# A change to a kernel

A Trainium2 kernel in Tile. Each change is traced through the code before it is run; then its result is given, and at the end why.

## The inputs

From the reference program:

~~~python
D_MODEL = 1024
BATCH = 1
SEQ = 256
DEPTH = 2
RET_HEADS = 4
RET_DK = 128
RET_DV = 256
RET_QK = RET_HEADS * RET_DK
RET_V = RET_HEADS * RET_DV
RET_CHUNK = 128
ROPE_BASE = 10000.0
SB_HEADS = 8
SB_DH = 64
SB_W = SB_HEADS * SB_DH
SB_BLOCK = 128
FF = ((8 * D_MODEL + 3 * 256 - 1) // (3 * 256)) * 256
NORM_EPS = 1e-6
IN_SPLITS = (RET_QK, RET_QK, RET_V, RET_V, SB_W, SB_W, SB_W, D_MODEL, D_MODEL)
IN_COLS = sum(IN_SPLITS)
CHUNK = 64
Q_BLOCK = 128
HEAD_DIM = 64
ROPE_DIM = HEAD_DIM // 4
ROPE_THETA = 500000.0
RMS_EPS = 1e-6
A_HEADS = D_MODEL // (2 * HEAD_DIM)
A_WIDTH = A_HEADS * HEAD_DIM
B_HEADS = D_MODEL // (4 * HEAD_DIM)
B_QK_WIDTH = B_HEADS * 2 * HEAD_DIM
B_VDIM = 2 * HEAD_DIM
B_WIDTH = B_HEADS * B_VDIM
C_WIDTH = D_MODEL // 2
CONV_W = 3
D_HEADS = D_MODEL // (2 * HEAD_DIM)
D_WIDTH = D_HEADS * HEAD_DIM
D_LEFT_CHUNKS = 8
D_BAND = (D_LEFT_CHUNKS + 1) * CHUNK
REL_CLIP = 128
X_HEADS = 4
X_HEAD_DIM = D_MODEL // X_HEADS
N_MEM = 256
D_FF = 2816
def setup_inputs(seed=0):
    out = dict(first_inputs(seed))
    for name, value in second_inputs(seed + 1).items():
        if name != "x":
            out[name + "_2"] = value
    return out
def setup_inputs(seed=0):
    import zlib
    import numpy as np
    out = dict(_drawn_inputs(seed))
    spreads = {}
    factors = {'odd_qk_gains_2': 8.0, 'x_qk_gains_2': 6.222}
    for name, (base, spread) in spreads.items():
        noise = np.random.default_rng([zlib.crc32(name.encode()), seed]).standard_normal(out[name].shape)
        drawn = base * np.exp(spread * noise) if base else spread * noise
        out[name] = jnp.asarray(drawn.astype(out[name].dtype))
    for name, factor in factors.items():
        out[name] = (out[name] * factor).astype(out[name].dtype)
    return out
~~~

## The kernel

This version passes the check below. Parts that the changes do not touch are left out, as marked.

~~~python
import math
from contextlib import ExitStack
import numpy as np
import concourse.bass as bass
import concourse.tile as tile
from concourse import mybir
from concourse._compat import with_exitstack
F32 = mybir.dt.float32
F32R = mybir.dt.float32r
BF16 = mybir.dt.bfloat16
I32 = mybir.dt.int32
AF = mybir.ActivationFunctionType
# ... lines 13 to 15 left out
P = 128
D = 1024
S = 256
NT = S // P
KD = D // P
FF = 2816
KF = FF // P
# ... lines 23 to 37 left out
C_INV, C_COLS = 1280, 1288
# ... lines 39 to 72 left out
class Chunk:
    def __init__(self, w, k0, nk, c0, n, name):
        self.w, self.k0, self.nk, self.c0, self.n, self.name = w, k0, nk, c0, n, name
        self.raw, self.parts, self.left = None, [], 0
    def get(self, k):
        hk = self.nk // 2
        hi, lo = self.parts[k // hk]
        return hi[:, k % hk, :], lo[:, k % hk, :]
class Turned:
    def __init__(self, net, name):
        self.net, self.name, self.tiles = net, name, {}
    def group(self, g, n=4):
        if g not in self.tiles:
            self.tiles[g] = tuple(
                self.net.bp.tile([P, NT, n, P], F32R, tag="b4", name=f"{self.name}{g}{x}") for x in "HL"
            )
        return self.tiles[g]
    def put(self, src, t, g, n=4):
        hi, lo = self.group(g, n)
        self.net.blocks_T(src, f"{self.name}p{t}{g}", hi[:, t], lo[:, t])
    def lhs(self, t):
# ... lines 94 to 96 left out
class Unit:
    def __init__(self, chunk, t, emit):
        self.chunk, self.t, self.emit = chunk, t, emit
        self.before, self.mid, self.after = [], [], []
        chunk.left += 1
class Net:
    RAW, SUBS = 3, 8
    def __init__(self, ctx, tc, a):
# ... lines 105 to 107 left out
        self.wr = pool("wr", self.RAW)
        self.wh = pool("wh", self.SUBS)
        self.wl = pool("wl", self.SUBS)
# ... lines 111 to 113 left out
        self.sp = pool("sp", 6)
        self.acc = pool("acc", 4, space=PSUM)
        self.sd = pool("sd", 4, space=PSUM)
# ... lines 117 to 122 stand in the diff
        self.cst = self.cp.tile([P, C_COLS], F32, tag="cst", name="cst")
        self.ident = self.cst[:, C_ID:C_ID + P]
        self.ntri = self.cst[:, C_NTRI:C_NTRI + P]
        self.nones = self.cst[:, C_NONE:C_NONE + P]
        self.nj = self.cst[:, C_NJ:C_NJ + P]
        self.kmask = self.cst[:, C_KM:C_KM + 2 * P]
        self.cmask = self.cst[:, C_CM:C_CM + 2 * P]
        self.upper = self.cst[:, C_U:C_U + 2 * P]
        self.inv = self.cst[:, C_INV:C_INV + 8]
        self.half = self.cp.tile([P, 16], F32, tag="half", name="half")
        nc.vector.memset(self.half, -0.5)
# ... lines 134 to 142 stand in the diff
        return self.t2.tile(list(shape), dt, tag="t2", name=name)
    def small(self, name, n=16, dt=F32, tag="s16"):
        return self.sp.tile([P, n], dt, tag=tag, name=name)
    def bank(self, name, shape=(P, 512)):
        return self.sd.tile(list(shape), F32, tag="sd", name=name)
    def evac(self, out, in_):
        self.flip = (self.flip + 1) % 3
        if self.flip:
            self.nc.scalar.copy(out=out, in_=in_)
        else:
            self.nc.vector.tensor_copy(out=out, in_=in_)
    def split(self, src, hi, lo):
        nc = self.nc
        self.last_split = nc.scalar.copy(out=hi, in_=src)
        nc.vector.tensor_tensor(out=lo, in0=src, in1=hi.bitcast(F32), op=ALU.subtract)
    def pe_T(self, srcs, out):
        for i, s in enumerate(srcs):
            self.nc.tensor.transpose(out=out[:, i, :], in_=s, identity=self.ident)
    def blocks_T(self, src, name, hi, lo):
        n = hi.shape[1]
        pt = self.bank(name, (P, n, P))
        self.pe_T([src[:, i * P:(i + 1) * P] for i in range(n)], pt)
        self.split(pt, hi, lo)
# ... lines 166 to 172 left out
    def spawn(self, name, gen):
        self.sides.append((name, gen))
# ... lines 175 to 179 left out
                self.sides.remove(item)
    def need(self, *names):
        def run():
# ... lines 183 to 192 stand in the diff
                    out=c.raw,
# ... lines 194 to 216 stand in the diff
            while len(u.chunk.parts) < 2:
                self.prefetch(1)
            u.emit(u)
            for f in u.after:
                f()
# ... lines 222 to 231 stand in the diff
    @staticmethod
    def seq(nch, head, tail):
        head = min(head, nch)
        tail = min(tail, nch - head)
        return (
            [(c, t) for t in range(NT) for c in range(head)]
            + [(c, t) for c in range(head, nch - tail) for t in range(NT)]
            + [(c, t) for t in range(NT) for c in range(nch - tail, nch)]
        )
    def proj(self, lhs, w, K, groups, evac, name, head=0, tail=0):
        nc = self.nc
        chunks = []
        for gi, (c0, n) in enumerate(groups):
            nk = min(2048 // n // 2 * 2, K)
            while K % nk:
                nk -= 2
            chunks += [(gi, Chunk(w, k0, nk, c0, n, f"{name}w{gi}_{k0}")) for k0 in range(0, K, nk)]
        banks = {}
        def emit(u, gi):
            c, t = u.chunk, u.t
            pieces = [(j, min(512, c.n - j)) for j in range(0, c.n, 512)]
            if c.k0 == 0:
                banks[gi, t] = [
                    self.acc.tile([P, 512], F32, tag="acc", name=f"{name}b{gi}_{t}_{j}") for j, _ in pieces
                ]
            lh, ll = lhs(t)
            pbs = banks[gi, t]
            last = c.k0 + c.nk == K
            def mms(k, ps):
                rh, rl = c.get(k)
                kk = c.k0 + k
                for i, (l, r) in enumerate(((lh, rh), (lh, rl), (ll, rh))):
                    for j, m in ps:
                        nc.tensor.matmul(
                            pbs[j // 512][:, :m], l(kk), r[:, j:j + m],
                            start=(kk == 0 and i == 0), stop=(kk == K - 1 and i == 2),
                        )
            if last and len(pieces) > 1:
                steps = [[(k, [p]) for k in range(c.nk)] for p in pieces]
            else:
                ks = [(k, pieces) for k in range(c.nk)]
                steps = [ks[:c.nk // 2], ks[c.nk // 2:]]
            for x in steps[0]:
                mms(*x)
            for f in u.mid:
                f()
            for x in steps[1]:
                mms(*x)
            if last:
                evac(gi, t, banks.pop((gi, t)))
        return [
            Unit(chunks[c][1], t, lambda u, gi=chunks[c][0]: emit(u, gi))
            for c, t in self.seq(len(chunks), head, tail)
        ]
    def projB(self, rhs, w, groups, evac, name):
        nc = self.nc
        units = []
        for gi, c0 in enumerate(groups):
            ch = Chunk(w, 0, KD, c0, 2 * P, f"{name}w{gi}")
            box = {}
            def emit(u, gi=gi, ch=ch, box=box):
                j = u.t
                if j == 0:
                    box["b"] = self.acc.tile([P, 2, S], F32, tag="acc", name=f"{name}b{gi}")
                ob = box["b"][:, j, :]
                rh, rl = rhs()
                for k in range(KD):
                    if k == KD // 2:
                        for f in u.mid:
                            f()
                    wh, wl = ch.get(k)
                    js = slice(j * P, (j + 1) * P)
                    for i, (l, r) in enumerate(((wh, rh), (wh, rl), (wl, rh))):
                        nc.tensor.matmul(
                            ob, l[:, js], r(k), start=(k == 0 and i == 0), stop=(k == KD - 1 and i == 2)
                        )
                if j == 1:
                    evac(gi, box["b"])
            units += [Unit(ch, j, emit) for j in range(2)]
# ... lines 311 to 317 stand in the diff
        ss = self.small(f"{name}ss", 4, tag="nss")
        hn = self.b4(f"{name}n")
        for j in range(2):
            cs = slice(j * 512, (j + 1) * 512)
            yield j
            nc.scalar.activation(
                out=hn[:, cs], in_=src[:, cs], func=AF.Square, scale=1.0 / 32.0, accum_out=ss[:, j:j + 1]
# ... lines 325 to 328 left out
        self.norm_out = (hn, ss[:, 3:4])
    def norm_scale(self, src, hn, rs, gain):
        for j in range(2):
            cs = slice(j * 512, (j + 1) * 512)
# ... lines 333 to 341 stand in the diff
                if scale == 1.0:
                    nc.vector.tensor_tensor(out=hs, in0=pbs[j], in1=hs, op=ALU.add)
                else:
                    nc.vector.scalar_tensor_tensor(
                        out=hs, in0=pbs[j], scalar=scale, in1=hs, op0=ALU.mult, op1=ALU.add
                    )
                if not nxt:
                    nc.sync.dma_start(out=self.out[0, t * P:(t + 1) * P, j * 512:(j + 1) * 512], in_=hs)
# ... lines 350 to 357 stand in the diff
        groups, meta = [], []
        for c in range(0, FF, 512):
            n = min(512, FF - c)
            groups += [(c, n), (FF + c, n)]
            meta += [("g", c, n), ("u", c, n)]
        def evac(gi, t, pbs):
            kind, c, n = meta[gi]
            if kind == "g":
                sg[t] = self.tmp(f"{name}s{c}_{t}")
                nc.scalar.activation(out=sg[t][:, :n], in_=pbs[0][:, :n], func=AF.Silu)
                return
            s = sg.pop(t)
            nc.vector.tensor_tensor(out=s[:, :n], in0=pbs[0][:, :n], in1=s[:, :n], op=ALU.mult)
            def turn():
# ... lines 372 to 380 stand in the diff
        for t in range(NT):
            pt = self.bank(f"{name}p{t}", (P, 4, P))
            self.pe_T([srcs[t][:, i * P:(i + 1) * P] for i in range(4)], pt)
            self.evac(out[:, :, t * P:(t + 1) * P], pt)
# ... lines 385 to 391 left out
    def mixer1(self, l, box, nxt):
        nc, a = self.nc, self.a
        w = a["w_in"][l]
        nm = f"m{l}"
        st = {}
        def tables():
# ... lines 398 to 404 stand in the diff
                st[key] = make()
            return st[key]
        groups = [
# ... lines 408 to 410 left out
        def evac(gi, t, pbs):
            pb = pbs[0]
            if gi < 2:
                sqk = get(("sqk", t), lambda: self.b4(f"{nm}sqk{t}"))
                if gi == 0:
                    nc.scalar.activation(out=sqk[:, 0:512], in_=pb, func=AF.Copy, scale=0.125)
                else:
                    nc.vector.tensor_copy(out=sqk[:, 512:1024], in_=pb)
            elif gi == 2:
                nc.scalar.copy(out=get(("sv", t), lambda: self.tmp(f"{nm}sv{t}")), in_=pb)
                if t == 1:
                    self.spawn("stick", stick())
            elif gi < 5:
                rope(gi - 3, t, pb)
                if gi == 4 and t == 1:
                    self.spawn("ropeT", rope_T())
            elif gi < 7:
                rv = get(("rv", t), lambda: self.b4(f"{nm}rv{t}"))
                nc.scalar.copy(out=rv[:, (gi - 5) * 512:(gi - 4) * 512], in_=pb)
            elif gi < 9:
                rg = get(("rg", t), lambda: self.b4(f"{nm}rg{t}"))
                nc.scalar.activation(out=rg[:, (gi - 7) * 512:(gi - 6) * 512], in_=pb, func=AF.Silu)
                if gi == 8 and t == 1:
                    self.spawn("ret", ret())
            else:
# ... lines 436 to 438 left out
                nc.scalar.activation(out=gt, in_=pb, func=AF.Tanh, scale=0.5)
        def rope(which, t, pb):
            tab = st["tab"][t]
            rqk = get(("rqk", t), lambda: self.b4(f"{nm}rqk{t}"))
            o = rqk[:, which * 512:(which + 1) * 512]
            x = pb.rearrange("p (h two d) -> p h two d", two=2, d=64)
            m = self.tmp(f"{nm}rm{which}_{t}")
            m4 = m.rearrange("p (h two d) -> p h two d", two=2, d=64)
            nc.vector.tensor_tensor(
                out=o.rearrange("p (h c) -> p h c", c=128), in0=pb.rearrange("p (h c) -> p h c", c=128),
                in1=tab[:, 768:896].unsqueeze(1).to_broadcast([P, 4, 128]), op=ALU.mult,
            )
            for i in range(2):
                ss = tab[:, 896 + 64 * i:960 + 64 * i].unsqueeze(1).to_broadcast([P, 4, 64])
                nc.vector.tensor_tensor(out=m4[:, :, i, :], in0=x[:, :, 1 - i, :], in1=ss, op=ALU.mult)
            nc.gpsimd.tensor_tensor(out=o, in0=o, in1=m, op=ALU.add)
        def stick():
# ... lines 456 to 458 left out
            sqT = self.to_T([x[:, 0:512] for x in sqk], nm + "sqT")
            yield
            skT = self.to_T([x[:, 512:1024] for x in sqk], nm + "skT")
            yield
# ... lines 463 to 481 stand in the diff
            def soft(pr, zs, ab):
                for i in range(2):
                    nc.vector.scalar_tensor_tensor(
                        out=ab[:, i, :], in0=zs[i][:, 0:384], scalar=0.0, in1=ab[:, i, :], op0=ALU.max, op1=ALU.add
                    )
                self.below_diag(ab)
            def suffix(pr, zs, ab):
                ex = self.b4(f"{nm}ex{pr}", F32, (P, 2, 384))
                for i in range(2):
                    z = zs[i]
                    nc.tensor.matmul(z[:, 0:384], self.ntri, ab[:, i, :], start=False, stop=True, skip_group_check=True)
                    nc.tensor.matmul(
                        z[:, 128:256], self.nones, ab[:, i, 256:384], start=False, stop=True, skip_group_check=True
# ... lines 495 to 498 left out
            def pv(pr, ex):
                ob = self.bank(f"{nm}so{pr}", (P, S))
                for i in range(2):
                    b, hh = 64 * i, 2 * pr + i
# ... lines 503 to 507 left out
                self.split(ob, sb[0][:, pr, :], sb[1][:, pr, :])
            ex = None
            for pr in range(4):
                zs, ab = scores(pr)
# ... lines 512 to 526 left out
        def ret():
# ... lines 528 to 540 left out
            for pr in range(2):
# ... lines 542 to 554 left out
                for t in range(NT):
# ... lines 556 to 567 left out
                    for i in range(2):
                        hh = 2 * pr + i
                        nc.vector.bn_stats(out=bn[t][:, hh * 6:hh * 6 + 6], in_=o[:, i, :])
                        nc.vector.bn_aggr(out=mv[t][:, hh * 2:hh * 2 + 2], in_=bn[t][:, hh * 6:hh * 6 + 6])
                    hs = slice(2 * pr, 2 * pr + 2)
# ... lines 573 to 575 left out
                for t in range(NT):
                    yield
                    for i in range(2):
                        hh = 2 * pr + i
# ... lines 580 to 583 left out
                        nc.vector.scalar_tensor_tensor(
                            out=gsl, in0=ob[t][:, i, :], scalar=mv[t][:, 2 * hh:2 * hh + 1], in1=gsl,
                            op0=ALU.subtract, op1=ALU.mult,
                        )
                    todo.append((pr, t))
# ... lines 589 to 595 stand in the diff
            nc.vector.scalar_tensor_tensor(out=o, in0=o, scalar=1.0, in1=pbs[0], op0=ALU.add, op1=ALU.mult)
        so = self.proj(
            lambda t: tuple(lambda k, x=x: st["sb"][x][:, k, t * P:(t + 1) * P] for x in range(2)),
            a["w_sb_o"][l], 4, [(0, 512), (512, 512)], ev_so, nm + "so",
        )
        so[0].before.append(self.need("stick"))
        mT = Turned(self, f"{nm}mT")
        def ev_ro(gi, t, pbs):
# ... lines 604 to 606 left out
            def turn():
                yield
                mT.put(o, t, gi)
            self.spawn(f"merge{gi}{t}", turn())
        ro = self.proj(
            lambda t: st["retT"].lhs(t), a["w_ret_o"][l], KD, [(0, 512), (512, 512)], ev_ro, nm + "ro", tail=2,
        )
        ro[0].before.append(self.need("ret"))
        oo = self.out_proj(mT.lhs, a["w_out"][l], KD, 0.5, nxt, nm + "o")
        oo[4].before.append(self.need("merge10", "merge00"))
        oo[6].before.append(self.need("merge11", "merge01"))
        return units + so + ro + oo
# ... lines 619 to 630 stand in the diff
        nc.vector.tensor_copy(out=self.cols, in_=pt[:, 0:24])
        for c, s in ((0, 0.0625), (1, 0.0625), (4, 0.0625), (5, 0.0625), (8, -0.125), (10, -0.125)):
            nc.vector.tensor_scalar(
                out=self.cols[:, c:c + 1], in0=self.cols[:, c:c + 1], scalar1=s, scalar2=None, op0=ALU.mult
            )
# ... lines 636 to 651 stand in the diff
        nc.vector.tensor_reduce(out=ls[:, 0:2], in_=lj, axis=AX.X, op=ALU.add)
        nc.scalar.activation(out=ls[:, 0:2], in_=ls[:, 0:2], func=AF.Exp)
        nc.vector.tensor_tensor(out=ls[:, 2:3], in0=ls[:, 0:1], in1=ls[:, 1:2], op=ALU.subtract)
        nc.vector.tensor_scalar(
            out=ls[:, 3:4], in0=ls[:, 2:3], scalar1=lam_init, scalar2=-1.0, op0=ALU.add, op1=ALU.mult
        )
        nlam = ls[:, 3:4]
# ... lines 659 to 666 stand in the diff
            nc.vector.tensor_scalar(out=r, in0=self.inv, scalar1=pf, scalar2=None, op0=ALU.mult)
            nc.vector.tensor_scalar(
                out=k, in0=r, scalar1=1.0 / (2.0 * math.pi), scalar2=MAGIC, op0=ALU.mult, op1=ALU.add
            )
            nc.vector.tensor_scalar(out=k, in0=k, scalar1=MAGIC, scalar2=None, op0=ALU.subtract)
# ... lines 672 to 680 left out
            nc.vector.tensor_scalar(
                out=k, in0=k, scalar1=-1.0, scalar2=math.pi / 2.0, op0=ALU.mult, op1=ALU.add
# ... lines 683 to 685 left out
            cs.append(sc)
        self.even_consts = (bq, fb, sl, nlam, cs)
    def head_rms(self, x, nh, dh, name):
        nc = self.nc
        sq = self.b4(f"{name}sq")
# ... lines 691 to 714 left out
    def soft_heads(self, qT, kT, K, mask, qt, g, sums, name):
        nc = self.nc
        nk = qt + 1
# ... lines 718 to 759 left out
    def attend64(self, qT, kT, K, mask, v, put, name):
        nc = self.nc
        box = {}
# ... lines 763 to 767 left out
        def turn(job):
            qt, g = job
            box["pt", job] = self.p_T(box.pop(("p", job)), 4, qt + 1, f"{name}pt{qt}{g}")
# ... lines 771 to 786 left out
        yield from self.pipeline([(qt, g) for qt in range(NT) for g in range(2)], [scores, turn, values])
    def even(self, e, layer, box, extra, nxt):
        nc, a = self.nc, self.a
        w = a["even_w_in_2"][e]
        nm = f"ev{layer}"
# ... lines 792 to 797 left out
        groups = [(1536, 344), (1880, 344), (2224, 344), (2568, 512), (0, 512), (512, 512), (1024, 512)]
        def evac(gi, t, pbs):
# ... lines 800 to 846 left out
        def prep_b(t):
            bq, _, _, _, cs = self.even_consts
# ... lines 849 to 873 left out
        def att_b():
            _, _, sl, nlam, _ = self.even_consts
            while any(n.startswith("bprep") for n, _ in self.sides):
                yield
            qT, kT = ([st.pop((x, t)) for t in range(NT)] for x in ("qB", "kB"))
            bv = [st.pop(("bv", t)) for t in range(NT)]
            box = {}
# ... lines 881 to 904 left out
            def turn(job):
                qt, g = job
                box["pt", job] = self.p_T(box.pop(("p", job)), 2, qt + 1, f"{nm}Bp{qt}{g}")
# ... lines 908 to 922 left out
        def subln(qt, ob):
            sl = self.even_consts[2]
# ... lines 925 to 928 left out
            rs = self.small(f"{nm}brs{qt}")
# ... lines 930 to 937 left out
        def prep_a(t):
# ... lines 939 to 941 left out
            ext = {}
            for n in "qk":
                ext[n] = st[n + "A", t] = self.b4(f"{nm}{n}A{t}", F32, (P, 8, P))
                nc.gpsimd.memset(ext[n][64:66], 1.0)
            cols = slice(t * P, (t + 1) * P)
            nc.gpsimd.dma_start(out=ext["q"][64:65], in_=cum[:, 1, cols])
            nc.gpsimd.dma_start(out=ext["k"][65:66], in_=cum[:, 0, cols])
# ... lines 949 to 952 left out
            self.heads_T(x[:, 0:512], ext["q"], self.cols[0:64, 8:9], f"{nm}qAp{t}")
            yield
            self.heads_T(x[:, 512:1024], ext["k"], self.cols[0:64, 9:10], f"{nm}kAp{t}")
        def att_a():
            while any(n.startswith("aprep") for n, _ in self.sides):
                yield
            qT, kT = ([st.pop((x, t)) for t in range(NT)] for x in ("qA", "kA"))
            av = [st.pop(("av", t)) for t in range(NT)]
            def put(qt, ob, rs):
                o = self.tmp(f"{nm}ao{qt}", (P, 8, 64))
                nc.vector.tensor_tensor(out=o, in0=ob, in1=rs, op=ALU.mult)
                def turn():
                    yield
# ... lines 966 to 972 stand in the diff
    def odd(self, o, layer, box, extra, nxt):
        nc, a = self.nc, self.a
        w = a["odd_w_in_2"][o]
        nm = f"od{layer}"
        st = {}
        cT = Turned(self, f"{nm}cT")
        def get(key, make):
            if key not in st:
                st[key] = make()
# ... lines 982 to 991 stand in the diff
                hk = self.b4(f"{nm}hk{g}", F32, (P, 4, S))
# ... lines 993 to 999 stand in the diff
                yield
                for i in range(0, 4, 2):
                    pb = self.bank(f"{nm}bp{g}{i}", (P, 2, S))
                    for j in range(2):
                        nc.tensor.matmul(pb[:, j, 0:P], hk[:, i + j, P:S], self.nj, start=True, stop=True)
                        nc.tensor.matmul(pb[:, j, P:S], hk[:, i + j, 0:P], self.nj, start=True, stop=True)
                    nc.vector.tensor_tensor(
                        out=b[:, i:i + 2, :], in0=pb, in1=self.kmask.unsqueeze(1).to_broadcast([P, 2, S]), op=ALU.add
                    )
                    yield
        def evac(gi, t, pbs):
            pb = pbs[0]
            if gi < 2:
                x = get(("dqk", t), lambda: self.b4(f"{nm}dqk{t}"))
                self.evac(x[:, gi * 512:(gi + 1) * 512], pb)
                if gi == 1:
                    self.spawn(f"dprep{t}", prep(t))
            else:
                nc.scalar.copy(out=get(("dv", t), lambda: self.tmp(f"{nm}dv{t}")), in_=pb)
                if t == 1:
                    self.spawn("attD", att())
        def prep(t):
            x = st.pop(("dqk", t))
            ss = self.head_rms(x, 16, 64, f"{nm}dn{t}")
# ... lines 1024 to 1033 left out
        def att():
            while any(n.startswith("dprep") or n == "bias" for n, _ in self.sides):
                yield
            qT, kT = ([st.pop((x, t)) for t in range(NT)] for x in "qk")
            dv = [st.pop(("dv", t)) for t in range(NT)]
            bm = st.pop("bm")
            def put(qt, ob, rs):
                ot = self.tmp(f"{nm}do{qt}", (P, 8, 64))
                nc.vector.tensor_tensor(out=ot, in0=ob, in1=rs, op=ALU.mult)
                def turn():
                    yield
                    cT.put(ot.rearrange("p h d -> p (h d)"), qt, 1)
                self.spawn("subln", turn())
            yield from self.attend64(qT, kT, 64, lambda h: bm[h // 4][:, h % 4, :], dv, put, nm + "A")
        def ev_c(gi, pb):
            kind, half = gi % 3, gi // 3
            if kind == 0:
                st["cc", half] = self.tmp(f"{nm}cc{half}", (P, 2, S))
                nc.scalar.copy(out=st["cc", half], in_=pb)
# ... lines 1053 to 1064 left out
            else:
                y = st.pop(("y", half))
                nc.vector.tensor_tensor(out=y, in0=pb, in1=y, op=ALU.mult)
                hi, lo = cT.group(0)
                for i in range(2):
                    b = 2 * half + i
# ... lines 1071 to 1077 stand in the diff
        )
        oo = self.out_proj(cT.lhs, a["odd_w_out_2"][o], KD, 1.0, nxt, nm + "o")
        oo[0].before.append(self.need("attD", "subln"))
        return units + conv + extra + oo
    def x_heads_T(self, src, dst, col, g, name):
        nc = self.nc
        pt = self.bank(f"{name}{g}", (P, 4, P))
        self.pe_T([src[:, (4 * g + i) * P:(4 * g + i + 1) * P] for i in range(4)], pt)
        for j in range(2):
            nc.vector.tensor_scalar(
                out=dst[:, 4 * g + j:4 * g + 4:2, :], in0=pt[:, j::2, :],
                scalar1=self.cols[:, col + j:col + j + 1], scalar2=None, op0=ALU.mult,
            )
    def memory(self, l):
        nc, a = self.nc, self.a
        nm = f"kv{l}"
        kv = {"mT": Turned(self, f"{nm}mT"), "k": {}, "kT": {}, "v": {}, "nv": 0}
        w = a["x_w_kv_2"][l]
        def norm():
# ... lines 1097 to 1110 stand in the diff
                    yield
        def prep(t):
# ... lines 1113 to 1123 stand in the diff
            if t not in kv[which]:
                kv[which][t] = self.b4(f"{nm}{which}{t}")
            self.evac(kv[which][t][:, (gi % 2) * 512:(gi % 2 + 1) * 512], pbs[0])
            if gi == 1:
                self.spawn(f"kprep{l}", prep(t))
            if gi > 1 and t == 1:
                kv["nv"] = gi - 1
        ks = self.proj(lambda t: kv["mT"].lhs(t), w, KD, [(0, 512), (512, 512)], evac, nm + "k")
        ks[0].before.append(self.need(f"mem{l}"))
        vs = self.proj(
            lambda t: kv["mT"].lhs(t), w, KD, [(1024, 512), (1536, 512)],
            lambda gi, t, pbs: evac(gi + 2, t, pbs), nm + "v",
        )
        kv["norm"] = lambda: self.spawn(f"mem{l}", norm())
        kv["ks"], kv["vs"] = ks, vs
        return kv
    def cross(self, l, box, kv, nxt):
        nc, a = self.nc, self.a
        nm = f"x{l}"
        qq = {}
        oT = Turned(self, f"{nm}oT")
        def attn(t):
# ... lines 1146 to 1152 left out
            kT = kv["kT"]
# ... lines 1154 to 1177 left out
            def turn(g):
                bx["pt", g] = self.p_T(bx.pop(("p", g)), 2, 2, f"{nm}pt{t}{g}")
                nc.vector.reciprocal(out=sums[:, 2 * g:2 * g + 2], in_=sums[:, 2 * g:2 * g + 2])
            def values(g):
# ... lines 1182 to 1192 left out
                nc.vector.tensor_tensor(
                    out=o.rearrange("p (h d) -> p h d", d=S), in0=ob,
                    in1=sums[:, 2 * g:2 * g + 2].unsqueeze(2).to_broadcast([P, 2, S]), op=ALU.mult,
# ... lines 1196 to 1198 left out
            yield from self.pipeline([0, 1], [scores, turn, values, back], lambda i: i < 2 or i - 2 < kv["nv"] or i > 3)
        def evac(gi, t, pbs):
            if t not in qq:
                qq[t] = self.b4(f"{nm}q{t}")
            self.evac(qq[t][:, gi * 512:(gi + 1) * 512], pbs[0])
            if gi == 1:
                self.spawn(f"xat{t}", attn(t))
        q = self.proj(box.lhs, a["x_w_q_2"][l], KD, [(0, 512), (512, 512)], evac, nm + "q", head=4)
        oo = self.out_proj(oT.lhs, a["x_w_o_2"][l], KD, 1.0, nxt, nm + "o", head=4)
        oo[0].before.append(self.need("xat0"))
        oo[4].before.append(self.need("xat1"))
        return q + kv["vs"] + oo
class Phase:
    def __init__(self, net, i, row, first=None):
        self.net, self.i, self.row, self.first = net, i, row, first
        self.box = Turned(net, f"n{i}T")
        self.hn = {}
    def load(self):
        self.g = self.net.gain(self.row, f"g{self.i}")
        if self.first is not None:
            self.gf = self.net.gain(self.first, f"gf{self.i}", pool="b4")
    def scaled(self, t, hn, rs):
# ... lines 1221 to 1230 stand in the diff
        net.norm_scale(h, hn, rs, self.g)
        self.hn[t] = hn
    def turn(self, t):
        hn = self.hn.pop(t)
        for g in range(2):
            self.box.put(hn[:, g * 512:(g + 1) * 512], t, g)
def forward(net, out, stages):
    a = net.a
    net.out = out
    rows = {
        "mix1": lambda l: a["norm_mix"][l],
        "ffn": lambda l: a["norm_ffn"][l],
# ... lines 1243 to 1247 left out
    phases = [
        Phase(net, i, rows[k](l), a["norm_final"] if (k, l) == ("f1", 0) else None)
        for i, (k, l) in enumerate(stages)
    ] + [None]
    second = any(k in ("mix2", "x") for k, _ in stages)
    units, marks = [], []
    kvs = {}
    for i, (k, l) in enumerate(stages):
        ph, nxt = phases[i], phases[i + 1]
        if k == "mix1":
            us = net.mixer1(l, ph.box, nxt)
# ... lines 1259 to 1265 stand in the diff
            kvs[l] = net.memory(l)
            mix = net.even if l % 2 == 0 else net.odd
            us = mix(l // 2, l, ph.box, kvs[l]["ks"], nxt)
            us[6].before.append(kvs[l]["norm"])
        else:
            us = net.cross(l, ph.box, kvs[l], nxt)
        if nxt:
# ... lines 1273 to 1282 stand in the diff
        phases[0].scaled(t, *net.norm_out)
# ... lines 1284 to 1294 stand in the diff
    ("f1", 0), ("mix2", 0), ("x", 0), ("f2", 0),
    ("f1", 1), ("mix2", 1), ("x", 1), ("f2", 1),
)
_INS = [
    "x", "norm_mix", "w_in", "w_ret_o", "w_sb_o", "w_out", "norm_ffn", "w_gate_up", "w_down", "norm_final",
    "mem_2", "positions_2", "ln_gains_2", "ffn1_w_in_2", "ffn1_w_out_2", "ffn2_w_in_2", "ffn2_w_out_2",
    "even_w_in_2", "even_f_bias_2", "even_qk_gains_2", "even_lambda_2", "even_subln_gain_2", "even_w_out_2",
    "odd_w_in_2", "odd_conv_w_2", "odd_qk_gains_2", "odd_rel_bias_2", "odd_w_out_2",
# ... lines 1303 to 1308 left out
def kernel(**inputs):
    import concourse.bacc as bacc
    from concourse.bass_utils import run_bass_kernel_spmd
    nc = bacc.Bacc("TRN2", target_bir_lowering=False, num_devices=1)
    consts, tables = shape_constants()
    arrays, aps = {}, {}
    for name in _INS + ["consts", "tables"]:
        arr = {"consts": consts, "tables": tables}.get(name)
        if arr is None:
# ... lines 1318 to 1327 left out
~~~

## The check

Each version is built for the chip and then run in the instruction-level simulator with its race detector on. The run must end, and the outputs must be finite and agree with the reference within bounds. A version can fail by a data race, a semaphore race, a deadlock, NaN or inf, wrong values, a read of memory that it has not written, or a refusal by the build. The simulator fills memory that was never written with NaN and refuses most reads of bytes that still belong to an earlier tile. Tile gives a tile its slot at its first write; tiles of one tag take their slots in the order in which the code first writes them, while other ready work may be reordered; a deadlock over slots is found when the kernel is built.

## Change 1, to the kernel above

~~~diff
--- before.py
+++ after.py
@@ -117,6 +117,7 @@
         self.dp = pool("dp", 1, space=bass.MemoryType.DRAM)
         self.flip = 0
         self.sides, self.late = [], []
+        self.split_pending = False
         self.order, self.nd, self.ns, self.done_chunks = [], 0, 0, 0
     def load_consts(self):
         nc, a = self.nc, self.a
@@ -134,9 +135,8 @@
         self.h = [self.cp.tile([P, D], F32, tag=f"h{t}", name=f"h{t}") for t in range(NT)]
         nc.sync.dma_start(out=self.h[0], in_=a["x"][0, 0:P, :])
         nc.scalar.dma_start(out=self.ident, in_=a["consts"][:, C_ID:C_ID + P])
-        nc.sync.dma_start(out=self.h[1], in_=a["x"][0, P:2 * P, :])
     def load_more(self):
-        self.nc.scalar.dma_start(out=self.cst[:, P:], in_=self.a["consts"][:, P:])
+        self.nc.sync.dma_start(out=self.cst[:, P:], in_=self.a["consts"][:, P:])
     def b4(self, name, dt=F32, shape=(P, D)):
         return self.bp.tile(list(shape), dt, tag="b4", name=name)
     def tmp(self, name, shape=(P, 512), dt=F32):
@@ -183,10 +183,10 @@
             while any(n in names for n, _ in self.sides):
                 self.tick()
         return run
-    def prefetch(self, n):
+    def prefetch(self, n, raw=RAW):
         nc = self.nc
         while True:
-            while self.nd < len(self.order) and self.nd - self.ns // 2 < self.RAW:
+            while self.nd < len(self.order) and self.nd - self.ns // 2 < raw:
                 c = self.order[self.nd]
                 c.raw = self.wr.tile([P, c.nk, c.n], F32, tag="wr", name=c.name + "r")
                 nc.sync.dma_start(
@@ -194,23 +194,29 @@
                     in_=c.w[c.k0 * P:(c.k0 + c.nk) * P, c.c0:c.c0 + c.n].rearrange("(k p) n -> p k n", p=P),
                 )
                 self.nd += 1
-            if n <= 0 or self.ns >= 2 * len(self.order) or self.ns - 2 * self.done_chunks >= self.SUBS:
+            if n <= 0 or not self.split_hi():
                 return
-            c = self.order[self.ns // 2]
-            i = self.ns % 2
-            hk = c.nk // 2
-            hi = self.wh.tile([P, hk, c.n], F32R, tag="wh", name=f"{c.name}h{i}")
-            lo = self.wl.tile([P, hk, c.n], F32R, tag="wl", name=f"{c.name}l{i}")
-            r = c.raw[:, i * hk:(i + 1) * hk, :]
-            nc.scalar.copy(out=hi, in_=r)
-            nc.vector.tensor_tensor(out=lo, in0=r, in1=hi.bitcast(F32), op=ALU.subtract)
-            c.parts.append((hi, lo))
-            self.ns += 1
+            self.split_lo()
             n -= 1
+    def split_hi(self):
+        if self.ns >= 2 * len(self.order) or self.ns - 2 * self.done_chunks >= self.SUBS:
+            return False
+        c = self.order[self.ns // 2]
+        i = self.ns % 2
+        hk = c.nk // 2
+        hi = self.wh.tile([P, hk, c.n], F32R, tag="wh", name=f"{c.name}h{i}")
+        self.nc.scalar.copy(out=hi, in_=c.raw[:, i * hk:(i + 1) * hk, :])
+        self.half_split = (c, i, hk, hi)
+        return True
+    def split_lo(self):
+        c, i, hk, hi = self.half_split
+        lo = self.wl.tile([P, hk, c.n], F32R, tag="wl", name=f"{c.name}l{i}")
+        self.nc.vector.tensor_tensor(
+            out=lo, in0=c.raw[:, i * hk:(i + 1) * hk, :], in1=hi.bitcast(F32), op=ALU.subtract
+        )
+        c.parts.append((hi, lo))
+        self.ns += 1
     def run(self, units):
-        for u in units:
-            if u.chunk not in self.order:
-                self.order.append(u.chunk)
         for u in units:
             for f in u.before:
                 f()
@@ -222,10 +228,14 @@
             u.chunk.left -= 1
             while self.done_chunks < len(self.order) and self.order[self.done_chunks].left == 0:
                 self.done_chunks += 1
+            if self.late:
+                self.prefetch(0)
+                self.split_pending and self.split_lo()
+                self.split_pending = False
+                late, self.late = self.late, []
+                for f in late:
+                    f()
             self.prefetch(1)
-            late, self.late = self.late, []
-            for f in late:
-                f()
             self.tick()
             ahead = self.ns - 2 * (self.order.index(u.chunk) + 1)
             self.prefetch(1 if ahead < 4 else 0)
@@ -311,7 +321,7 @@
         return units
     def gain(self, row, name, pool=None):
         g = self.gp.tile([P, D], F32, tag="gain", name=name) if pool is None else self.b4(name)
-        self.nc.scalar.dma_start(out=g, in_=row.partition_broadcast(P))
+        self.nc.sync.dma_start(out=g, in_=row.partition_broadcast(P))
         return g
     def norm_stats(self, src, name):
         nc = self.nc
@@ -333,9 +343,10 @@
             self.nc.vector.scalar_tensor_tensor(
                 out=hn[:, cs], in0=src[:, cs], scalar=rs, in1=gain[:, cs], op0=ALU.mult, op1=ALU.mult
             )
-    def out_proj(self, lhs, w, K, scale, nxt, name, head=0):
+    def out_proj(self, lhs, w, K, scale, nxt, name, head=0, tail=2):
         nc = self.nc
         def evac(gi, t, pbs):
+            self.split_pending = bool(nxt) and self.split_hi()
             gen = self.norm_stats(self.h[t], f"{name}n{t}") if nxt else iter(range(2))
             for j in gen:
                 hs = self.h[t][:, j * 512:(j + 1) * 512]
@@ -350,8 +361,8 @@
             if nxt:
                 hn, rs = self.norm_out
                 self.late.append(lambda: nxt.scaled(t, hn, rs))
-        return self.proj(lhs, w, K, [(0, D)], evac, name, head, tail=2)
-    def ffn(self, box, w_gu, w_dn, scale, nxt, name):
+        return self.proj(lhs, w, K, [(0, D)], evac, name, head, tail=tail)
+    def ffn(self, box, w_gu, w_dn, scale, nxt, name, wide=False):
         nc = self.nc
         act = Turned(self, f"{name}a")
         sg = {}
@@ -372,9 +383,10 @@
                 yield
                 act.put(s, t, c // 512, n // P)
             self.spawn("act", turn())
-        up = self.proj(box.lhs, w_gu, KD, groups, evac, name + "u", head=2)
-        dn = self.out_proj(act.lhs, w_dn, KF, scale, nxt, name + "d")
-        dn[-6].before.append(self.need("act"))
+        up = self.proj(box.lhs, w_gu, KD, groups, evac, name + "u", head=4 if wide else 3)
+        dn = self.out_proj(act.lhs, w_dn, KF, scale, nxt, name + "d",
+                           tail=4 if nxt and nxt.first is not None else 2)
+        dn[-8].before.append(self.need("act"))
         return up + dn
     def to_T(self, srcs, name):
         out = self.b4(name, F32, (P, 4, S))
@@ -398,7 +410,7 @@
             st["tab"] = []
             for t in range(NT):
                 tb = self.b4(f"{nm}tab{t}")
-                nc.scalar.dma_start(out=tb, in_=a["tables"][t])
+                nc.sync.dma_start(out=tb, in_=a["tables"][t])
                 st["tab"].append(tb)
         def get(key, make):
             if key not in st:
@@ -463,19 +475,17 @@
             sb = tuple(self.b4(f"{nm}sb{x}", F32R, (P, 4, S)) for x in "HL")
             st["sb"] = sb
             def scores(pr):
-                zs, ab = [], self.b4(f"{nm}az{pr}", F32, (P, 2, 384))
+                ab = self.b4(f"{nm}az{pr}", F32, (P, 2, 384))
+                zs = [self.bank(f"{nm}z{pr}_{i}") for i in range(2)]
+                for c, m, first in ((0, 256, True), (256, 128, False)):
+                    for i in range(2):
+                        b = 64 * i
+                        nc.tensor.matmul(
+                            zs[i][:, c:c + m], skT[b:b + 64, pr, c // 2:c // 2 + 128],
+                            sqT[b:b + 64, pr, 256 - m:256], start=first, stop=True, skip_group_check=not first,
+                        )
                 for i in range(2):
-                    b = 64 * i
-                    z = self.bank(f"{nm}z{pr}_{i}")
-                    nc.tensor.matmul(
-                        z[:, 0:256], skT[b:b + 64, pr, 0:128], sqT[b:b + 64, pr, 0:256], start=True, stop=True
-                    )
-                    nc.tensor.matmul(
-                        z[:, 256:384], skT[b:b + 64, pr, 128:256], sqT[b:b + 64, pr, 128:256],
-                        start=False, stop=True, skip_group_check=True,
-                    )
-                    zs.append(z)
-                    nc.scalar.activation(out=ab[:, i, :], in_=z[:, 0:384], func=AF.Abs)
+                    nc.scalar.activation(out=ab[:, i, :], in_=zs[i][:, 0:384], func=AF.Abs)
                 nc.scalar.activation(out=ab, in_=ab, func=AF.Exp, scale=-1.0)
                 nc.scalar.activation(out=ab, in_=ab, func=AF.Ln, bias=1.0)
                 return zs, ab
@@ -589,7 +599,7 @@
             while todo:
                 yield
                 finish(*todo.pop(0))
-        units = self.proj(box.lhs, w, KD, groups, evac, nm + "p", head=2)
+        units = self.proj(box.lhs, w, KD, groups, evac, nm + "p", head=3)
         units[0].before.append(tables)
         def ev_so(gi, t, pbs):
             o = st["gs", gi, t]
@@ -619,12 +629,14 @@
     def setup2(self):
         nc, a = self.nc, self.a
         rows = self.tmp("rows", (24, P))
-        q = nc.scalar
+        q = nc.sync
         q.dma_start(out=rows[0:8, :], in_=a["x_qk_gains_2"].rearrange("l i (j p) -> (l i j) p", p=P))
         for i in range(2):
             q.dma_start(out=rows[8:10, i * 64:(i + 1) * 64], in_=a["even_qk_gains_2"][0, 0:2, :])
             q.dma_start(out=rows[10:12, i * 64:(i + 1) * 64], in_=a["odd_qk_gains_2"][0])
         q.dma_start(out=rows[12:24, :], in_=a["odd_conv_w_2"][0].rearrange("w (b p) -> (w b) p", p=P))
+        for _ in range(4):
+            yield
         pt = self.bank("rowsT")
         nc.tensor.transpose(out=pt[:, 0:24], in_=rows, identity=self.ident[0:24, 0:24])
         self.cols = self.cp.tile([P, 24], F32, tag="cols", name="cols")
@@ -636,16 +648,18 @@
     def setup_even(self, e, lam_init):
         nc, a = self.nc, self.a
         bq = self.cp.tile([P, 2, 64], F32, tag="bqg", name="bqg")
-        nc.scalar.dma_start(out=bq, in_=a["even_qk_gains_2"][e, 2:4, :].partition_broadcast(P))
+        nc.sync.dma_start(out=bq, in_=a["even_qk_gains_2"][e, 2:4, :].partition_broadcast(P))
         fb = self.cp.tile([P, 8], F32, tag="fb", name="fb")
-        nc.scalar.dma_start(out=fb, in_=a["even_f_bias_2"][e].partition_broadcast(P))
+        nc.sync.dma_start(out=fb, in_=a["even_f_bias_2"][e].partition_broadcast(P))
         sl = self.cp.tile([P, P], F32, tag="sl", name="sl")
-        nc.scalar.dma_start(out=sl, in_=a["even_subln_gain_2"][e].partition_broadcast(P))
+        nc.sync.dma_start(out=sl, in_=a["even_subln_gain_2"][e].partition_broadcast(P))
         nc.vector.tensor_scalar(out=sl, in0=sl, scalar1=1.0 - lam_init, scalar2=None, op0=ALU.mult)
         lp = self.tmp("lp", (P, 2, 2, 64))
-        nc.scalar.dma_start(
+        nc.sync.dma_start(
             out=lp, in_=a["even_lambda_2"][e].rearrange("(a b) d -> a b d", b=2).partition_broadcast(P)
         )
+        yield
+        yield
         lj = self.tmp("lj", (P, 2, 64))
         nc.vector.tensor_tensor(out=lj, in0=lp[:, :, 0, :], in1=lp[:, :, 1, :], op=ALU.mult)
         ls = self.cp.tile([P, 4], F32, tag="ls", name="ls")
@@ -659,8 +673,11 @@
         cs = []
         for t in range(NT):
             pi = self.cp.tile([P, 1], I32, tag=f"pi{t}", name=f"pi{t}")
-            nc.scalar.dma_start(out=pi, in_=a["positions_2"][0, t * P:(t + 1) * P].unsqueeze(1))
+            nc.sync.dma_start(out=pi, in_=a["positions_2"][0, t * P:(t + 1) * P].unsqueeze(1))
             pf = self.cp.tile([P, 1], F32, tag=f"pf{t}", name=f"pf{t}")
+            yield
+            yield
+            yield
             nc.vector.tensor_copy(out=pf, in_=pi)
             r = self.cp.tile([P, 8], F32, tag=f"rr{t}", name=f"rr{t}")
             k = self.cp.tile([P, 8], F32, tag=f"rk{t}", name=f"rk{t}")
@@ -966,7 +983,7 @@
                     cT.put(o.rearrange("p h d -> p (h d)"), qt, 0)
                 self.spawn("subln", turn())
             yield from self.attend64(qT, kT, 66, lambda h: self.cmask, av, put, nm + "A")
-        units = self.proj(box.lhs, w, KD, groups, evac, nm + "p", head=2)
+        units = self.proj(box.lhs, w, KD, groups, evac, nm + "p", head=3)
         oo = self.out_proj(cT.lhs, a["even_w_out_2"][e], KD, 1.0, nxt, nm + "o")
         oo[0].before.append(self.need("attA", "attB", "subln"))
         return units + extra + oo
@@ -982,10 +999,10 @@
             return st[key]
         def bias():
             ext = self.tmp("ext", (8, 384))
-            nc.scalar.dma_start(out=ext[:, 0:257], in_=a["odd_rel_bias_2"][o])
+            nc.sync.dma_start(out=ext[:, 0:257], in_=a["odd_rel_bias_2"][o])
             nc.vector.tensor_copy(out=ext[:, 257:384], in_=ext[:, 256:257].to_broadcast([8, 127]))
             dr = self.dp.tile([8, 384], F32, tag="ext", name="extd")
-            nc.scalar.dma_start(out=dr, in_=ext)
+            nc.sync.dma_start(out=dr, in_=ext)
             yield
             st["bm"] = []
             for g in range(2):
@@ -993,7 +1010,7 @@
                 src = bass.AP(
                     tensor=dr.tensor, offset=dr.offset + g * 4 * 384 + 1, ap=[[1, P], [384, 4], [1, S]]
                 )
-                nc.scalar.dma_start(out=hk, in_=src)
+                nc.sync.dma_start(out=hk, in_=src)
                 b = self.b4(f"{nm}bm{g}", F32, (P, 4, S))
                 st["bm"].append(b)
                 yield
@@ -1071,7 +1088,7 @@
                     self.split(
                         y[:, i, :].rearrange("p (t c) -> p t c", c=P), hi[:, :, b, :], lo[:, :, b, :]
                     )
-        units = self.proj(box.lhs, w, KD, [(1536, 512), (2048, 512), (2560, 512)], evac, nm + "p", head=2)
+        units = self.proj(box.lhs, w, KD, [(1536, 512), (2048, 512), (2560, 512)], evac, nm + "p", head=3)
         units[0].before.append(lambda: self.spawn("bias", bias()))
         conv = self.projB(
             box.rhs, w, [c + 256 * half for half in range(2) for c in (512, 1024, 0)], ev_c, nm + "c"
@@ -1097,14 +1114,15 @@
             g = self.gain(a["ln_gains_2"][l, 3], f"{nm}g", pool="b4")
             for t in range(NT):
                 x = self.b4(f"{nm}m{t}")
-                nc.scalar.dma_start(out=x, in_=a["mem_2"][0, t * P:(t + 1) * P, :])
-                yield
-                yield
+                nc.sync.dma_start(out=x, in_=a["mem_2"][0, t * P:(t + 1) * P, :])
+                for _ in range(4):
+                    yield
                 for _ in self.norm_stats(x, f"{nm}n{t}"):
                     pass
                 hn, rs = self.norm_out
                 yield
                 self.norm_scale(x, hn, rs, g)
+                yield
                 yield
                 for i in range(2):
                     kv["mT"].put(hn[:, i * 512:(i + 1) * 512], t, i)
@@ -1113,11 +1131,14 @@
             x = kv["k"].pop(t)
             ss = self.head_rms(x, 4, 256, f"{nm}kn{t}")
             yield
+            yield
             self.head_scale(x, 4, 256, ss)
             yield
+            yield
             kT = self.b4(f"{nm}kT{t}", F32, (P, KD, P))
-            for g in range(2):
-                self.x_heads_T(x, kT, 4 * l + 2, g, f"{nm}kp{t}")
+            self.x_heads_T(x, kT, 4 * l + 2, 0, f"{nm}kp{t}")
+            yield
+            self.x_heads_T(x, kT, 4 * l + 2, 1, f"{nm}kp{t}")
             kv["kT"][t] = kT
         def evac(gi, t, pbs):
             which = "k" if gi < 2 else "v"
@@ -1221,10 +1242,7 @@
         net = self.net
         h = net.h[t]
         if self.first is not None:
-            net.norm_scale(h, hn, rs, self.gf)
-            for j in range(2):
-                cs = slice(j * 512, (j + 1) * 512)
-                net.nc.vector.tensor_copy(out=h[:, cs], in_=hn[:, cs])
+            net.norm_scale(h, h, rs, self.gf)
             for _ in net.norm_stats(h, f"n{self.i}f{t}"):
                 pass
             hn, rs = net.norm_out
@@ -1259,7 +1277,7 @@
         elif k == "ffn":
             us = net.ffn(ph.box, a["w_gate_up"][l], a["w_down"][l], 1.0, nxt, f"f{l}")
         elif k == "f1":
-            us = net.ffn(ph.box, a["ffn1_w_in_2"][l], a["ffn1_w_out_2"][l], 0.5, nxt, f"p{l}")
+            us = net.ffn(ph.box, a["ffn1_w_in_2"][l], a["ffn1_w_out_2"][l], 0.5, nxt, f"p{l}", wide=l == 0)
         elif k == "f2":
             us = net.ffn(ph.box, a["ffn2_w_in_2"][l], a["ffn2_w_out_2"][l], 0.5, nxt, f"q{l}")
         elif k == "mix2":
@@ -1273,10 +1291,16 @@
             us[0].before.append(nxt.load)
             us[-1].mid.append(lambda nxt=nxt: nxt.turn(0))
         if i:
-            us[1].mid.append(lambda ph=ph: ph.turn(1))
+            heads = [j for j, u in enumerate(us[:5]) if u.t == 0 and all(v.t == 0 for v in us[:j])]
+            us[heads[-1]].mid.append(lambda ph=ph: ph.turn(1))
         units += us
+    for u in units:
+        if u.chunk not in net.order:
+            net.order.append(u.chunk)
     net.load_consts()
     phases[0].load()
+    net.prefetch(0, 1)
+    net.nc.sync.dma_start(out=net.h[1], in_=a["x"][0, P:2 * P, :])
     for t in range(NT):
         for _ in net.norm_stats(net.h[t], f"first{t}"):
             pass
@@ -1284,11 +1308,12 @@
     for t in range(NT):
         phases[0].turn(t)
     def setup():
-        net.load_more()
         if second:
-            net.setup2()
-            net.setup_even(0, 0.8 - 0.6 * math.exp(0.0))
-    units[1].before.append(setup)
+            yield from net.setup2()
+            yield from net.setup_even(0, 0.8 - 0.6 * math.exp(0.0))
+    units[2].before.append(net.load_more)
+    at = 150 if len(units) > 300 else 1
+    units[at].before.append(lambda: net.spawn("setup", setup()))
     net.run(units)
 STAGES = (
     ("mix1", 0), ("ffn", 0), ("mix1", 1), ("ffn", 1),
~~~

### Trace

1. The hunks, in order.
   - `split_pending` is initialised.
   - The `h[1]` load leaves `load_consts`, and `load_more` moves to the sync queue.
   - `prefetch` gains `raw`. Its split becomes `split_hi` (tag `wh`) and `split_lo` (tag `wl`).
   - `run` no longer fills `order`. Late work now runs before `prefetch(1)`.
   - Gain, table, setup, bias and memory loads move to `nc.sync`.
   - `out_proj` issues `split_hi` in its evacuation and takes `tail`. `ffn` takes heads of 3 or 4 and waits at `dn[-8]`.
   - `scores` interleaves four matmuls over two `sd` banks.
   - The setups become generators, and memory and kprep get extra yields.
   - `scaled` normalises in place.
   - `forward` places `turn(1)` at the last head unit, fills `order`, prefetches one raw chunk, loads `h[1]`, calls `load_more` at unit 2 and spawns setup at unit 150.

2. `def prefetch(self, n, raw=RAW)`: does `RAW` resolve? The default is evaluated in the class body, after `RAW, SUBS = 3, 8`. It does.

3. Can `split_hi` in the evacuation read a raw chunk that has not been loaded? Each `prefetch(1)` first raises `nd` until `nd - ns//2` is 3 or the list ends, then splits at most one half and, if it did, raises `nd` again. Afterwards `nd - ns//2` is 3 unless the list has ended, so `order[ns//2].raw` exists. At the list end, `self.ns >= 2 * len(self.order)` returns False.

4. Can a second `split_hi` overwrite `half_split`? The evacuation is the last act of `emit`, and the `len(u.chunk.parts) < 2` loop runs before it. With `nxt` set, the evacuation always appends to `late`, so `if self.late:` is taken. There, `prefetch(0)` stops at `n <= 0` before calling `split_hi`, and `split_lo` follows. With `nxt` None, the flag is False. Nothing printed appends to `u.after`.

5. Could `prefetch(0)` reuse the raw slot between the two halves? `ns` is not yet raised. Loading chunk `nd` needs `nd - 3 < ns//2`, meaning both halves of chunk `nd-3` are finished. A half-split chunk is never evicted. For `wh`, `split_hi` requires `ns - 2*done_chunks < 8`, so sub `ns-8` belongs to a finished chunk whose matmuls are all written. That holds one unit early too, because `left` is decremented later, which only makes the test stricter.

6. Do heads or tails of 4 exhaust the eight subs and loop for ever? With head 4, chunks 0 to 3 need subs 0 to 7 while `done` is 0. The last split tests 7 < 8 and passes. Tail 4 in the layer-1 `ffn` has chunks 7 to 10 with `done` = 7, which is again eight subs. The next head begins only after those chunks finish, since every tail unit precedes it.

7. Accumulator banks. With head 3, groups are two chunks wide. Unit 0 opens g0/t0 and unit 1 closes it. Unit 2 opens g1/t0, unit 3 opens g0/t1, unit 4 closes that, and unit 5 opens g1/t1. Two or fewer stay open. In a down projection each t holds two banks, four in all. Tail 4 still uses four, and t0's two are freed first. `pool("acc", 4)` covers it.

8. `dn[-8].before` replaces `dn[-6]`. Down has 11 chunks and 22 units. With tail 4 the last eight are c7..c10 at t0, then at t1, so c10/t0 is index -5. With tail 2 it is -3. The wait at -8 precedes both reads of act group 5 (k = 20, 21). Under tail 4 the old -6 would also have preceded index -5; the new place is only earlier.

9. `turn(1)` needs `hn[1]` from the previous stage's last unit. That unit's late work runs in `run` before the next unit. With head 3, `heads` is [0,1,2], giving `us[2].mid`, and the first t=1 unit is 3. With head 4 it is `us[3]`, and the first t=1 unit is 4. `turn(0)` at `us[-1].mid` comes after t0's evacuation at -3, or at -5 with tail 4 and in `cross`, whose `out_proj` has head 4. Both orders hold.

10. `scores`. For c=0, m=256: keys 0:128, queries 0:256, columns 0:256. For c=256, m=128: `c // 2` = 128 gives keys 128:256, queries 128:256, columns 256:384. These equal the old operands. Does the interleave clear another group's bits? The Trainium skill's PSUM page says a starting matmul clears bits of its own bank only. z0 and z1 are separate banks, and the second matmul in each finds columns 256:384 clear and overwrites. Different row tiles of one tiling mode in flight together (here partitions 0:64 and 64:128) may not write the same quadrant of one bank, and here each bank sees one row tile. Both `Abs` reads follow the writes of their bank under Tile's dependencies.

11. `net.norm_scale(h, h, rs, self.gf)`: an elementwise `scalar_tensor_tensor` reads and writes the same 512 columns, with no shift. `rs` was computed before it. The old path copied `hn` into `h`, so the values are identical. The following `norm_stats` reads the new `h`.

12. Who writes `cst[:, P:]` before its first reader? `load_more` is at unit 2. `blocks_T` before that uses only `ident`, loaded on scalar. The first side reading `ntri` is `stick`, spawned at gi 2, t 1, which is unit 11. `h[1]` is loaded before the `norm_stats` loop. `order` is filled before `prefetch(0, 1)`, which loads one chunk and returns.

13. Setup timing. `mix1` has 13 groups, hence 52 units, plus 4 + 8 + 8 = 72. `ffn` has 44 + 22 = 66. Two layers give 276 and f1 gives 342, so the total passes 300 and `at` = 150. Setup needs about 4+2+3+3 yields. `cols` and `even_consts` are first used after unit 342, roughly 190 ticks later. The body of `tick` is partly left out, but nothing printed starves a side. `inv` has been loaded since unit 2.

14. Slots held over yields. `rows` (tag `t2`) lives about five ticks beside `sv0` and `sv1`, and then `lp` takes its place. `rm` and `lj` are opened and spent within one call, so the peak seen is about four. The gate tiles and the depth of `t2` are left out. `rowsT` is written and evacuated in one step, like any other transient `sd` bank.

15. The memory norm now spans about 18 ticks from `us[6]`. `need("mem…")` still precedes `ks[0]`. Its own peak of `b4` tiles is the same, though it is held longer. kprep needs about six ticks, and after `ks` there are 8 `out_proj` units and four `q` units before the first attention side. The `b4` depth is left out, so this stays a small residual risk.

16. Queue moves. Does a sync DMA waiting on a `b4` slot block weights for ever? Its wait is for readers written earlier in the code, as long as live tiles fit. Of the sync DMAs, those readers need only ones issued earlier. `dr` is written and then read through a raw AP, both on one queue as before. One queue does not order them, as the DMA page warns. The order must come from a semaphore Tile derives from `dr.tensor`, and the move neither adds nor removes that dependency.

17. Weighing. No printed line yields a fault. The riskiest new access is the split in two parts, where `hi` is written in the evacuation and `lo` after `prefetch(0)`. It is closed by `n <= 0 or not self.split_hi()` and by `ns` rising only in `split_lo`. What remains is slot pressure in `t2` and `b4` from the longer lives. The forecast is a pass.

Verdict before the run: it passes the check (chance of passing: 86 in 100).

### Result

The version passed the check.

## Why change 1 passed

A near version read memory that it had not written, or went out of bounds:

~~~text
RuntimeError: Attempt to read data for sbuf tensor cst_89 (id: 6) accessed memory that's uninitialized
~~~

From that version to this one (the hunks that bear on the fault; 4 others are left out):

~~~diff
--- before.py
+++ after.py
@@ -1307,8 +1309,8 @@
         phases[0].turn(t)
     def setup():
-        net.load_more()
         if second:
             yield from net.setup2()
             yield from net.setup_even(0, 0.8 - 0.6 * math.exp(0.0))
+    units[2].before.append(net.load_more)
     at = 150 if len(units) > 300 else 1
     units[at].before.append(lambda: net.spawn("setup", setup()))
~~~

The weak place is the load of `self.cst[:, P:]`. It holds every constant except `ident`: `ntri`, `nones`, `kmask`, `cmask`, `upper`, `inv` and others. The change moves setup from `units[1]` to unit 150, since the stages give 342 or more units (72 + 66 twice, then 66). The first printed reader is in `stick`, spawned in `evac` at `gi == 2`, `t == 1`. With `head=3` that is chunk 5 at t 1, unit 11.

The line that keeps it right is `units[2].before.append(net.load_more)`. The load is written at unit 2, ahead of the `self.ntri` and `self.nones` matmuls in `suffix`, and Tile orders a read after a write that precedes it in the code.

The near version had `net.load_more()` as the first line of the generator `setup()`, spawned at unit 150, so layer 0's `stick` read those columns with no write before it in the program. The message names `cst_89` as uninitialized, which fits. It does not name the reader; `stick` (`below_diag`, whose body is left out, or `suffix`) is the likely one. The deciding rule, most reads of never-written memory are refused, as this one was, comes from the message and the stated check; the order comes from the code. The four other differing hunks are not printed; the heading of the diff sets them apart from those that bear on the fault.

The trace in hindsight. The deciding step is 12, which asks who writes `cst[:, P:]` before its first reader and finds unit 2 against unit 11. Recounted, both hold, as do step 13's 342 units and step 15's 18 yields. Step 17 names the split pair as the riskiest access, while the near run failed on the constants that step 12 had closed. Steps 13, 14 and 15 rest partly on left-out lines: the body of `tick` and the depths of `t2` and `b4`. Step 16 rests on how Tile orders the raw AP on `dr`. The pass settles slot pressure and the raw AP for the build and the simulator, and nothing about the chip.

To carry over. When one-time loads are moved into a side task spawned later, list each buffer region they write and compare the unit of its first reader with the new unit of the write, for early stages as well as the stage the setup mainly serves.
